# A change to a kernel

A Trainium2 kernel in raw Bass. Each change is traced through the code before it is run; then its result is given, and at the end why.

## The inputs

From the reference program:

~~~python
D_MODEL = 1024
BATCH = 1
SEQ = 512
DEPTH = 1
DEC_BATCH = 8
DEC_SEQ = 4
PAST_LEN = 256
PAGE_SIZE = 128
RET_HEADS = 4
RET_DK = 128
RET_DV = 128
RET_WIDTH = RET_HEADS * RET_DV
RET_CHUNK = 128
MOBA_HEADS = 8
MOBA_DH = 64
MOBA_WIDTH = MOBA_HEADS * MOBA_DH
MOBA_BLOCK = 256
MOBA_TOPK = 3
MOBA_QBLOCK = 128
N_GROUPS = 4
EXPERTS_PER_GROUP = 8
N_EXPERTS = N_GROUPS * EXPERTS_PER_GROUP
EXPERT_TOPK = 2
EXPERT_HIDDEN = 128
ALPHA = (2 * DEPTH) ** 0.25
BETA = (8 * DEPTH) ** -0.25
LN_EPS = 1e-5
W_IN = 4 * RET_WIDTH + 3 * MOBA_WIDTH + 2 * D_MODEL
kernel_name = "hybrid_retention_moba_hmoe_step"
F32 = jnp.float32
~~~

The reference program's inputs, by name, type and shape:

~~~text
x_prompt: float32 [1, 512, 1024]
x_sample: float32 [8, 4, 1024]
cache_k: float32 [1, 20, 128, 8, 64]
cache_v: float32 [1, 20, 128, 8, 64]
state_ret: float32 [1, 8, 4, 128, 128]
page_table: int32 [8, 2]
w_in: float32 [1, 1024, 5632]
b_merge: float32 [1, 2048]
gn_g: float32 [1, 512]
w_br_ret: float32 [1, 512, 1024]
w_br_moba: float32 [1, 512, 1024]
w_out: float32 [1, 1024, 1024]
ln1_g: float32 [1, 1024]
ln1_b: float32 [1, 1024]
w_router_group: float32 [1, 1024, 4]
b_router_group: float32 [1, 4]
w_router_expert: float32 [1, 4, 1024, 8]
b_router_expert: float32 [1, 4, 8]
w_exp_gate: float32 [1, 32, 1024, 128]
w_exp_up: float32 [1, 32, 1024, 128]
w_exp_down: float32 [1, 32, 128, 1024]
ln2_g: float32 [1, 1024]
ln2_b: float32 [1, 1024]
~~~

## The kernel

This version passes the check below. Parts that the changes do not touch are left out, as marked.

~~~python
from contextlib import ExitStack
import numpy as np
import concourse.bass as bass
from concourse import mybir
F32 = mybir.dt.float32
F32R = mybir.dt.float32r
I32 = mybir.dt.int32
U32 = mybir.dt.uint32
ALU = mybir.AluOpType
ACT = mybir.ActivationFunctionType
AX = mybir.AxisListType.X
P = 128
D = 1024
KD = D // P
NP, NS = 512, 32
T = NP + NS
HALF = T // 2
TT = NP // P + 1
SB, SL = 8, 4
PAST, PAGE = 256, 128
NPG = PAST // PAGE
RH, MH, DH = 4, 8, 64
G = 512
NE, NG, EPG = 32, 4, 8
CAP = 64
PAIRS = NE // 2
# ... lines 27 to 32 stand in the diff
GAMMAS = [1.0 - 2.0 ** (-5.0 - h) for h in range(RH)]
MK, RK, RV, RG, MV, MQ, RQ = range(7)
FM_OF = {MK: 0, RK: 1, MQ: 2, RQ: 3}
# ... lines 36 to 42 stand in the diff
    CO[_n] = (_o, _w)
    _o += _w
NCONST = _o
def constants():
    c = np.zeros((P, NCONST), np.float64)
    def put(name, rows, val):
        o, w = CO[name]
        c[:rows, o:o + w] = np.asarray(val, np.float64).reshape(rows, w)
# ... lines 51 to 54 left out
    put("iota", P, np.tile(p, (P, 1)))
# ... lines 56 to 58 left out
    put("slopes", P, np.tile(slopes, (P, 1)))
# ... lines 60 to 68 left out
    put("qdec_s", P, np.tile(np.stack([np.exp(g * (j % SL + 1)) for g in lg], 0)[None], (P, 1, 1)))
    put("kdec_s", NS, np.stack([ks * np.exp(g * (SL - 1 - j % SL)) for g in lg], 1))
    put("bcol", P, np.tile((np.arange(SB)[:, None] == j[None, :] // SL)[None], (P, 1, 1)))
# ... lines 72 to 75 left out
    put("pastbias", 2 * MH * SL, np.tile(slopes[q // SL][:, None] * (np.arange(PAST)[None, :] - (PAST + q % SL)[:, None]),
# ... lines 77 to 82 left out
    put("newbias", 2 * MH * SL, nb)
    put("i4", P, np.tile(np.arange(NG), (P, 1)))
# ... lines 85 to 91 stand in the diff
    return c.astype(np.float32)
class Chain:
    def __init__(self, eng, sem):
        self.eng, self.sem, self.n = eng, sem, 0
# ... lines 96 to 101 left out
    def link(self, ins):
        self.wait(self.mark(ins))
# ... lines 104 to 110 stand in the diff
        def sem(name):
            return ctx.enter_context(nc.semaphore(name))
        OM, TM = 0, 2560
        XT = TM + 5 * 2560
        FM = XT + KD * T
        RING = 5120
        EW = 3 * D
        ARENA = RING + 8 * EW
# ... lines 119 to 128 left out
        arena = sb("arena", [P, ARENA])
# ... lines 130 to 137 left out
        x_tm = tile3(0, TT, D)
        def expert(s):
            if s >= 8:
                return (cst[:, P:P + EW], scratch[:, 2048:2048 + EW],
                        w_ring[:, :, :].rearrange("p a n -> p (a n)")[:, 0:EW])[s - 8]
            at = RING + (s + 3) % 8 * EW
            return arena[:, at:at + EW]
        xa_hi, xa_lo = under(0, [("xa_hi", [P, KD, T]), ("xa_lo", [P, KD, T])])
        o_hi, = under(KD * T, [("o_hi", [P, KD, T])])
        work = sb("work", [P, 2 * KD * T])
        merged = work[:, 0:KD * T].rearrange("p (k t) -> p k t", k=KD)
        kv_s = work[:, 4352:8448].rearrange("p (u m n) -> p u m n", u=2, m=2)
        x1T = work[:, 4352:8704].rearrange("p (k t) -> p k t", k=KD)
        rst = work[:, 8448:8576]
        xg = work[:, 0:2048].rearrange("p (u n) -> p u n", u=2)
        xgT = work[:, 2048:4096].rearrange("p (u k t) -> p u k t", u=2, k=KD)
        yo = work[:, 4352:6400].rearrange("p (u n) -> p u n", u=2)
# ... lines 155 to 161 stand in the diff
        br = sb("br", [P, NG + NE])
        bm = sb("bm", [P, 16])
        w_hi0, w_lo0 = under(3072, [("w_hi0", [P, D]), ("w_lo0", [P, D])])
        w_hi, w_lo = [w_hi0, w_hi1], [w_lo0, w_lo1]
        scratch = sb("scratch", [P, 5120])
        small = sb("small", [P, 2, 5])
# ... lines 168 to 174 left out
        qds = scratch[:, 4864:4992].rearrange("p (h q) -> p h q", h=RH)
        sds = scratch[:, 4992:5120].rearrange("p (h q) -> p h q", h=RH)
        km = tile3(TM, 2, G, NS)
        SLOT_AT = [0, P, 3 * P, 6 * P, 10 * P]
        logit_s = w_ring[:, 2:4, :].rearrange("p a n -> p (a n)")
        pt_s = arena[:, TM + 1024:TM + 2560]
# ... lines 181 to 187 stand in the diff
        t_b = scratch[:, 1088:2176].rearrange("p (u t) -> p u t", u=2)
        ln_g = scratch[:, 0:1024]
        ln_b = scratch[:, 1024:2048]
        logs = scratch[:, 2048:2048 + TT * 36].rearrange("p (t n) -> p t n", t=TT)
        rtr = scratch[:, 2304:5120]
        oh_lo = work[:, 0:2 * TT * P].rearrange("p (n q) -> p n q", n=2 * TT)
        oh_hi = work[:, 2 * TT * P:2 * TT * (P + COLS)].rearrange("p (n q) -> p n q", n=2 * TT)
        nmax, ssum = small[:, 0], small[:, 1]
        gstat = sb("gstat", [P, RH * TT, 6])
        gmv = sb("gmv", [P, RH * TT, 2])
        gstd = sb("gstd", [P, RH * TT])
# ... lines 199 to 207 stand in the diff
        pt_i = sb("pt_i", [1, SB * NPG], I32)
        ps = ctx.enter_context(nc.psum_tensor("ps", [P, 8, 512], F32))
        def C(name, rows=P):
            o, w = CO[name]
            return cst[0:rows, o:o + w]
        ident = C("ident")
# ... lines 214 to 217 left out
        s_par = sem("parameters_loaded")
        s_cst = sem("constants_loaded")
# ... lines 220 to 227 stand in the diff
        s_proj = sem("proj_done")
        s_pev = sem("proj_evacuated")
# ... lines 230 to 278 left out
        s_var = sem("variance_ready")
        s_std = sem("std_ready")
        s_x1 = sem("x1_ready")
        s_x1s = sem("x1_stored")
# ... lines 283 to 291 left out
        s_idx = sem("slot_tokens_ready")
        s_nov = sem("overflow_count_ready")
        s_e = [sem(f"expert_loaded{s}") for s in range(8)]
        s_last = [sem(f"last_experts_loaded{s}") for s in range(3)]
        s_gx = [sem(f"tokens_gathered{u}") for u in range(2)]
        s_xt = sem("tokens_transposed")
        s_xc = sem("tokens_copied")
        s_gu = sem("gate_up_done")
# ... lines 300 to 303 left out
        s_dn = sem("down_done")
        s_ye = sem("expert_rows_evacuated")
        s_ys = [sem(f"expert_rows_stored{u}") for u in range(2)]
        s_ovi = sem("overflow_index_ready")
# ... lines 308 to 321 stand in the diff
        dm = sb("dm", [P, TT])[:]
        lohi = sb("lohi", [P, 2, 2, TT], I32)
# ... lines 324 to 367 left out
        def _(sp):
# ... lines 369 to 391 left out
            def pages(b, u):
                for pg in range(NPG):
                    r = sp.value_load(pt_i[0:1, bass.ds(b * NPG + pg, 1)], min_val=0, max_val=kT_pool.shape[0] - 1)
                    sp.dma_start(kv_s[:, u, 0, :].rearrange("p (c t) -> p c t", c=4)[:, :, pg * PAGE:(pg + 1) * PAGE],
                                 kT_pool[bass.ds(r, 1)].rearrange("o c p t -> p (o c) t")).then_inc(s_kv[u], 16)
                    sp.dma_start(kv_s[:, u, 1, pg * 512:(pg + 1) * 512],
                                 v_pool[bass.ds(r, 1)].rearrange("o p n -> p (o n)")).then_inc(s_kv[u], 16)
# ... lines 399 to 410 left out
            def store_pass(i, refill):
# ... lines 412 to 425 left out
                sp.dma_start(rpv[bass.ds(i, 1)].rearrange("o k v -> (o k) v"), rst).then_inc(s_rst, 16)
# ... lines 427 to 452 left out
            sp.dma_start(x_tm[:, 0:4, :], x_d[0:NP].rearrange("(t p) n -> p t n", p=P)).then_inc(s_x, 16)
            sp.dma_start(x_tm[0:NS, 4, :], x_d[NP:T]).then_inc(s_x, 16)
            sp.wait_ge(s_cb, 8)
            sp.wait_ge(s_mg, 10)
            sp.dma_start(ln_g, ln1_g.partition_broadcast(P)).then_inc(s_ln1, 16)
            sp.dma_start(ln_b, ln1_b.partition_broadcast(P)).then_inc(s_ln1, 16)
            for s in range(5):
                sp.dma_start(expert(s), experts_d[s]).then_inc(s_e[s], 16)
            sp.dma_start(expert(10), experts_d[NE - 1]).then_inc(s_last[2], 16)
            for t in range(TT):
                sp.wait_ge(s_x1, t + 1)
                rows = P if t < 4 else NS
                sp.dma_start(x1_d[t * P:t * P + rows], x_tm[0:rows, t, :]).then_inc(s_x1s, 16)
            sp.wait_ge(s_y, TT)
            for s in (5, 6, 7):
# ... lines 468 to 477 stand in the diff
                sp.dma_start(expert(8 + s), experts_d[NE - 3 + s]).then_inc(s_last[s], 16)
            with sp.Fori(0, 2) as i:
                for q in range(4):
                    sp.wait_ge(s_dn, 4 * i + q + 1)
# ... lines 482 to 494 stand in the diff
                with sp.Fori(0, nov) as i:
                    sp.wait_ge(s_dn, PAIRS + i)
                    for s in range(2):
# ... lines 498 to 505 stand in the diff
            sp.wait_ge(s_finl, 1)
            sp.dma_start(y_sample.rearrange("b l n -> (b l) n"), x_tm[0:NS, 4, :]).then_inc(s_out, 16)
            sp.wait_ge(s_sto[0], 64)
            sp.wait_ge(s_sto[1], 64)
            sp.wait_ge(s_x1s, 16 * TT)
# ... lines 511 to 513 left out
        def _(pe):
            mm = nc.tensor.matmul
# ... lines 516 to 534 left out
            pe.sem_inc(s_tr, 2)
            pe.sem_inc(s_s, nS)
            pe.sem_inc(s_t, nT)
            pe.sem_inc(s_o, nO)
            pe.sem_inc(s_gu, 1)
# ... lines 540 to 551 left out
            def turn(n, j):
# ... lines 553 to 558 left out
                tr(ps[0:NS, b + 1, 0:P], stage[:, j % 2, NP:T], P).then_inc(s_tr, 1)
# ... lines 560 to 573 left out
            def gate_half(i, q):
                u, half = q // 2, q % 2
# ... lines 576 to 579 left out
            with pe.Fori(0, 4) as i:
# ... lines 581 to 620 left out
                def products(jb):
# ... lines 622 to 632 left out
                    elif jb[0] == "samp":
                        u = jb[1]
                        pr = pt(SAMP, 3 * 2 * NS).rearrange("p (k q) -> p k q", k=3)[:, :, u * NS:(u + 1) * NS]
                        for c in range(4):
                            for src in range(NPG + 1):
                                for h in range(2):
                                    cols = slice(c * P + h * DH, c * P + (h + 1) * DH)
# ... lines 640 to 775 left out
            def turn_tokens(n, u, par):
                pe.wait_ge(s_gx[u], par)
                pe.wait_ge(s_xc, n)
# ... lines 779 to 781 left out
            def gate_up(slots, u, loaded):
# ... lines 783 to 788 left out
                m.then_inc(s_gu, 1)
# ... lines 790 to 792 left out
            def down(n, slots, u):
                pe.wait_ge(s_hc, n + 1)
                pe.wait_ge(s_ye, n + 1)
# ... lines 796 to 799 left out
                m.then_inc(s_dn, 1)
            pe.wait_ge(s_x1c, TT)
            pe.wait_ge(s_idx, 1)
            turn_tokens(0, 0, 16)
            def four_pairs(i):
                for q in range(4):
                    n, u = 4 * i + q, q % 2
                    pe.wait_ge(s_xc, n + 1)
# ... lines 808 to 820 left out
            nov = pe.value_load(ev_i[0:1, 2 * OVP:2 * OVP + 1], min_val=0, max_val=OVP)
            with pe.If(nov > 0):
                with pe.Fori(0, nov) as i:
                    pe.wait_ge(s_ovg, 16 * (i + 1))
                    pe.wait_ge(s_xc, PAIRS + 1 + i)
                    for k in range(KD):
                        m = tr(ps[:, k // 4, (k % 4) * P:(k % 4 + 1) * P], xg[:, 0, k * P:(k + 1) * P], P)
                    m.then_inc(s_xt, 1)
                    pe.wait_ge(s_xc, PAIRS + 2 + i)
                    gate_up((0, 1), 0, lambda s: (s_ovw, 32 * (i + 1)))
# ... lines 831 to 836 stand in the diff
            for q in range(XQ):
                act.dma_start(xT[:, q * KD // XQ:(q + 1) * KD // XQ, :], xT_d[:, q * KD // XQ:(q + 1) * KD // XQ, :]
                              ).then_inc(s_xT[q], 16)
            act.dma_start(ident, const_d[:, 0:P]).then_inc(s_id, 16)
# ... lines 841 to 845 left out
            act.sem_inc(s_pev, 2)
            act.sem_inc(s_ghe, 2)
            act.sem_inc(s_cgs, 2)
            act.sem_inc(s_tu, 1)
            def to_stage(i, copied):
                for j in range(4):
# ... lines 852 to 855 left out
                        act.wait_ge(s_fmc, n + 1)
                    A(stage[:, j % 2].rearrange("p (h c) -> p h c", h=2), ps[:, 2 * (j % 2):2 * (j % 2) + 2, 0:HALF],
# ... lines 858 to 866 stand in the diff
            act.wait_ge(s_trd, 2 + 16)
            A(rg_t[:, 0:4, :], rg_t[:, 0:4, :], ACT.Silu)
            A(rg_t[0:NS, 4, :], rg_t[0:NS, 4, :], ACT.Silu).then_inc(s_sig, 1)
            for g in (MQ, RQ):
                for j in range(4):
                    act.wait_ge(s_proj, 4 * g + j + 1)
                    A(fm[:, 4 * FM_OF[g] + j, :].rearrange("p (h c) -> p h c", h=2),
                      ps[:, 2 * (j % 2):2 * (j % 2) + 2, 0:HALF], ACT.Identity,
                      scale=DH ** -0.5 if g == MQ else 1.0).then_inc(s_pev, 1)
            act.wait_ge(s_par, 64)
            with act.Fori(0, 4) as i:
                def gate_copy(q):
                    u, half = q // 2, q % 2
                    act.wait_ge(s_gh, 4 * i + q + 1)
                    A(merged[:, bass.ds(2 * i + u, 1), half * HALF:(half + 1) * HALF].rearrange("p o n -> p (o n)"),
                      ps[:, q % 2, 0:HALF], ACT.Identity, bias=bm[:, bass.ds(2 * i + u, 1)]).then_inc(s_ghe, 1)
# ... lines 883 to 889 left out
                def copy_probs(jb):
                    act.wait_ge(s_t, nT * i + nT + T_IDX[jb] + 1)
                    if jb[0] == "moba":
                        act.wait_ge(s_o, before_in_slot(i, jb, O_IDX, nO))
                        w = P * (jb[2] + 1)
                        A(pt(jb, w), ps[:, TBANK, 0:w], ACT.Identity).then_inc(s_tu, 1)
                    else:
                        act.wait_ge(s_o, nO * i + O_IDX[("samp", 1)] + 1)
                        A(pt(jb, 6 * NS).rearrange("p (k q) -> p k q", k=3),
                          ps[:, TBANK, 0:3 * P].rearrange("p (k q) -> p k q", k=3)[:, :, 0:2 * NS],
                          ACT.Identity).then_inc(s_tu, 1)
# ... lines 901 to 917 left out
            A(xc_hi[:, :, :], xT, ACT.Identity).then_inc(s_xch, 1)
# ... lines 919 to 922 left out
            A(gs[0:NS, :, 4], gv[0:NS, :, 4, 1], ACT.Sqrt, bias=C("eps", NS)).then_inc(s_gsq, 1)
            act.wait_ge(s_rst, 80)
            for t in range(TT):
# ... lines 926 to 928 left out
                A(o_hi[:, 0:4, t * P:t * P + r], ps[:, b, :].rearrange("p (c n) -> p c n", c=4)[:, :, 0:r],
                  ACT.Identity).then_inc(s_otc, 1)
                if t < 4:
                    act.wait_ge(s_ot, 2 * t + 2)
                    A(o_hi[:, 4:8, t * P:(t + 1) * P], ps[:, b + 1, :].rearrange("p (c n) -> p c n", c=4),
                      ACT.Identity).then_inc(s_otc, 1)
                else:
                    act.wait_ge(s_ou, nO * 4 + 2)
                    A(o_hi[:, 4:8, NP:T], oTs[:, 4:8, :], ACT.Identity).then_inc(s_otc, 1)
            act.wait_ge(s_ghe, 2 + 16)
            A(work[:, 0:KD * T], work[:, 0:KD * T], ACT.Sigmoid).then_inc(s_gas, 1)
            for u in range(2):
                act.wait_ge(s_sto[u], 64)
            with act.Fori(0, 4) as i:
                for u in range(2):
                    act.wait_ge(s_cg, 2 * i + u + 1)
                    act.wait_ge(s_mg, 2 * i + u + 1)
                    A(gb_s[:, u].rearrange("p (h c) -> p h c", h=2), ps[:, 2 * u:2 * u + 2, 0:HALF], ACT.Sigmoid,
                      bias=bm[:, bass.ds(8 + 2 * i + u, 1)]).then_inc(s_cgs, 1)
            def std(n, r):
                act.wait_ge(s_var, n + 1)
                A(lsd[0:r, n:n + 1], lmv[0:r, n % 2, 1:2], ACT.Sqrt, bias=C("eps", r)).then_inc(s_std, 1)
            for t in range(TT):
# ... lines 952 to 954 left out
                for q in range(2):
                    m = A(x1T[:, 4 * q:4 * q + 4, t * P:t * P + r],
                          ps[:, 4 + q, :].rearrange("p (c n) -> p c n", c=4)[:, :, 0:r], ACT.Identity)
                m.then_inc(s_x1c, 1)
            act.wait_ge(s_gexp_i, 1)
# ... lines 960 to 969 stand in the diff
                    act.wait_ge(s_gu, n)
                for q in range(2):
                    m = A(xgT[:, u, 4 * q:4 * q + 4, :], ps[:, q, :].rearrange("p (c n) -> p c n", c=4), ACT.Identity)
                m.then_inc(s_xc, 1)
            def silu(n, u):
                act.wait_ge(s_gu, n + 2)
                A(sg[:, u], ps[:, 2 + u, 0:P], ACT.Silu).then_inc(s_sl, 1)
            def copy_hidden(n, u):
                act.wait_ge(s_ht, n + 1)
                A(hidT[:, u], ps[:, 2 + u, 2 * P:3 * P], ACT.Identity).then_inc(s_hc, 1)
            copy_tokens(0, 0)
            with act.Fori(0, 4) as i:
                for q in range(4):
                    n = 4 * i + q
                    act.wait_ge(s_h, n + 1)
# ... lines 985 to 990 stand in the diff
                with act.Fori(0, nov) as i:
# ... lines 992 to 1012 stand in the diff
                    pool.wait_ge(s_pev, n + 3)
                    pv.tensor_copy(fm[:, bass.ds(n, 1), :].rearrange("p o n -> p (o n)"), stage[:, j % 2]
# ... lines 1015 to 1023 left out
            pv.tensor_tensor(rg_t[0:NS, 4, :], rg_t[0:NS, 4, :], gng[0:NS], ALU.mult).then_inc(s_rg, 1)
            pool.wait_ge(s_rg, 1)
            pool.wait_ge(s_pev, 30)
            pool.wait_ge(s_trd, 22)
            pool.wait_ge(s_kst, 32)
            pv.tensor_tensor(qds, fm[:, 4 * FM_OF[RQ]:4 * FM_OF[RQ] + 4, NP:T],
# ... lines 1030 to 1036 stand in the diff
                    pv.tensor_copy(qz[DH * u:DH * (u + 1), u, :],
                                   fm[DH * u:DH * (u + 1), bass.ds(4 * FM_OF[MQ] + i, 1), 0:NP]
                                   .rearrange("p o n -> p (o n)")).then_inc(s_stg, 1)
# ... lines 1040 to 1059 left out
                pv.tensor_tensor(k_st, rk_t[:, 0:4, bass.ds(i * P, P)],
                                 C("kdec").rearrange("p (h t) -> p h t", h=RH)[:, bass.ds(i, 1), :]
                                 .rearrange("p o t -> p (o t)").unsqueeze(2).to_broadcast([P, 4, P]),
                                 ALU.mult).then_inc(s_stg, 1)
                pool.wait_ge(s_stg, 6 * i + 5)
                queries(1)
                pool.wait_ge(s_stg, 6 * i + 6)
            pool.wait_ge(s_xch, 1)
# ... lines 1068 to 1106 stand in the diff
            v = nc.vector
            ch = Chain(dve, dve_c)
            dve.sem_inc(s_trd, 2)
            dve.sem_inc(s_su, 2)
            dve.sem_inc(s_ou, 2)
            dve.sem_inc(s_mg, 2)
            dve.sem_inc(s_ye, 2)
# ... lines 1114 to 1122 stand in the diff
                dve.wait_ge(s_hi, split_before + 1)
                v.tensor_tensor(w_lo[b][:], w_ring[:, j, :], w_hi[b][:].bitcast(F32), ALU.subtract).then_inc(done, 1)
            split_weights(0, 0, 16, 0, s_sp)
            for q in range(XQ):
                k = slice(q * KD // XQ, (q + 1) * KD // XQ)
# ... lines 1128 to 1147 left out
            v.tensor_tensor(sds[0:NS], ps[0:NS, SBANK, 0:RH * NS].rearrange("p (h q) -> p h q", h=RH),
                            C("sdecay", NS).rearrange("p (h q) -> p h q", h=RH), ALU.mult).then_inc(s_ret, 1)
            dve.wait_ge(s_kst, 32)
            dve.wait_ge(s_rg, 1)
            with dve.Fori(0, 4) as i:
                def scores(jb):
# ... lines 1154 to 1156 left out
                    if jb[0] == "ret":
# ... lines 1158 to 1161 left out
                        v.tensor_tensor(sd[:, KT_OFF[kb]:KT_OFF[kb] + w], ps[:, bank, 0:w],
                                        C("decay").rearrange("p (h n) -> p h n", h=RH)[:, bass.ds(i, 1), 0:w]
                                        .rearrange("p o n -> p (o n)"), ALU.mult).then_inc(s_su, 1)
# ... lines 1165 to 1186 left out
                def invert(jb, r):
                    dve.wait_ge(s_exp, nT * i + T_IDX[jb] + 1)
                    sl_ = ssum[0:r, slot(jb):slot(jb) + 1]
                    v.reciprocal(sl_, sl_).then_inc(s_inv, 1)
# ... lines 1191 to 1259 left out
            for t in range(TT):
                r = P if t < 4 else NS
                b = 4 + 2 * (t % 2)
                for q in range(2):
                    dve.wait_ge(s_otc, 2 * t + q + 1)
                    o = (slice(None), slice(4 * q, 4 * q + 4), slice(t * P, t * P + r))
                    if q == 1 and t == 4:
                        src = oTs[:, 4:8, :]
                    else:
                        src = ps[:, b + q, :].rearrange("p (c n) -> p c n", c=4)[:, :, 0:r]
                    v.tensor_tensor(o_lo[o], src, o_hi[o].bitcast(F32), ALU.subtract).then_inc(s_olo, 1)
            def merge(n, u):
                dve.wait_ge(s_cgs, n + 3)
                dve.wait_ge(s_cb, n + 1)
                at = bass.ds(n, 1) if not isinstance(n, int) else slice(n, n + 1)
# ... lines 1275 to 1294 left out
            def row_stats(n, z, r):
                for q in range(2):
                    m = v.bn_stats(lst[0:r, n % 2, q, :], z[:, q * 512:(q + 1) * 512])
                ch.link(m)
                v.bn_aggr(lmv[0:r, n % 2], lst[0:r, n % 2].rearrange("p a b -> p (a b)")).then_inc(s_var, 1)
            def inverse_std(n, r):
                dve.wait_ge(s_std, n + 1)
                ch.link(v.reciprocal(lsd[0:r, n:n + 1], lsd[0:r, n:n + 1]))
# ... lines 1303 to 1319 left out
            tt_, ts_, tr_ = v.tensor_tensor, v.tensor_scalar, v.tensor_reduce
# ... lines 1321 to 1357 left out
            tt_(dgl, gl, bc(gmax, NG), ALU.subtract).then_inc(s_gexp_i, 1)
# ... lines 1359 to 1365 left out
            tt_(dm, m2, m1, ALU.subtract).then_inc(s_gexp_i, 1)
# ... lines 1367 to 1371 left out
            tt_(sel, s1.rearrange(flat), s2.rearrange(flat), ALU.add).then_inc(s_msk, 1)
# ... lines 1373 to 1409 left out
            for c in range(2):
                o = slice(c * TT, (c + 1) * TT)
                v.tensor_tensor(oh_lo[:, o], C("iota").unsqueeze(1).to_broadcast([P, TT, P]),
# ... lines 1413 to 1422 stand in the diff
            L(tr_(evs[0:1, 0:OVT], ev[0:1], AX, ALU.add))
            L(v.memset(ev_i[:], 0))
            L(ts_(ev_i[0:1, 0:OVT], evs[0:1, 0:OVT], float(NE - 1), None, ALU.min))
            L(ts_(evs[0:1, 32:32 + OVP], C("iota", 1)[:, 0:OVP], 2.0, incl[0:1, NE - 1:NE], ALU.mult, ALU.is_lt))
            L(tr_(evs[0:1, 50:51], evs[0:1, 32:32 + OVP], AX, ALU.add))
            v.tensor_copy(ev_i[0:1, 2 * OVP:2 * OVP + 1], evs[0:1, 50:51]).then_inc(s_nov, 1)
# ... lines 1429 to 1494 stand in the diff
    import concourse.bacc as bacc
    from concourse.bass_utils import run_bass_kernel_spmd
# ... lines 1497 to 1503 left out
    at = dict(zip((RQ, RK, RV, RG, MQ, MK, MV), range(0, 7 * G, G)))
# ... lines 1505 to 1532 left out
    outs = [(1, NP, D), (SB, SL, D), (1, 1, NP, MH, DH), (1, 1, NP, MH, DH), (1, 1, RH, P, P),
            (1, SB, SL, MH, DH), (1, SB, SL, MH, DH), (1, SB, RH, P, P)]
    nc = bacc.Bacc("TRN2", target_bir_lowering=False, num_devices=1)
    args = [nc.dram_tensor(n, a.shape, mybir.dt.from_np(a.dtype), kind="ExternalInput").ap()
# ... lines 1537 to 1543 stand in the diff
~~~

## The check

Each version is built for the chip and then run in the instruction-level simulator with its race detector on. The run must end, and the outputs must be finite and agree with the reference within bounds. A version can fail by a data race, a semaphore race, a deadlock, NaN or inf, wrong values, a read of memory that it has not written, or a refusal by the build. The simulator fills memory that was never written with NaN and refuses most reads of bytes that still belong to an earlier tile.

## Change 1, to the kernel above

~~~diff
--- before.py
+++ after.py
@@ -27,6 +27,8 @@
 OVT = (2 * T) // CAP + 1
 OVP = (OVT + 1) // 2
 COLS = PAIRS + OVP
+EMPTY = 4096
+ROWS = 2 * T + COLS
 ALPHA = 2.0 ** 0.25
 EPS = 1e-5
 BIG = 1e30
@@ -36,7 +38,7 @@
 _CW = [("ident", P), ("before", P), ("ones", P), ("iota", P), ("dist", 512), ("slopes", MH),
        ("decay", RH * 512), ("kdec", RH * 4), ("sdecay", RH * NS), ("qdec_s", RH * NS), ("kdec_s", RH),
        ("bcol", SB * NS), ("brow", SB), ("headmask", 4 * MH), ("pastbias", PAST), ("newbias", SB // 2 * NS),
-       ("i4", NG), ("i8", EPG), ("e64", NE), ("tokid", TT), ("valid", TT), ("iv", OVT), ("eps", 1)]
+       ("i4", NG), ("i8", EPG), ("e64", NE), ("tokid", 2 * TT), ("valid", TT), ("iv", OVT), ("eps", 1)]
 CO = {}
 _o = 0
 for _n, _w in _CW:
@@ -85,7 +87,7 @@
     put("i8", P, np.tile(np.arange(EPG), (P, 1)))
     put("e64", P, np.tile(CAP * np.arange(NE), (P, 1)))
     tok = p[:, None] + P * np.arange(TT)[None, :]
-    put("tokid", P, np.where(tok < T, tok, 0))
+    put("tokid", P, np.stack([np.where(tok < T, tok + c_ * T - EMPTY, 0) for c_ in range(2)], 1))
     put("valid", P, tok < T)
     put("iv", P, np.tile(np.arange(OVT), (P, 1)))
     put("eps", P, np.full((P, 1), EPS))
@@ -104,7 +106,7 @@
 def hybrid_step(nc, xT_d, x_d, w_tiles, w_out_d, w_router, b_router, b_merge, gn_g, ln1_g, ln1_b, ln2_g, ln2_b,
                 experts_d, kT_pool, v_pool, page_table, state_d, const_d,
                 y_prompt, y_sample, k_prompt, v_prompt, ret_prompt, k_sample, v_sample, ret_sample,
-                x1_d, slots_d):
+                x1_d, rows_d):
     with ExitStack() as ctx:
         def sb(name, shape, dt=F32):
             return ctx.enter_context(nc.sbuf_tensor(name, shape, dt))
@@ -155,7 +157,10 @@
         sg = work[:, 6400:6656].rearrange("p (u n) -> p u n", u=2)
         hid = work[:, 6656:6912].rearrange("p (u n) -> p u n", u=2)
         hidT = work[:, 6912:7168].rearrange("p (u n) -> p u n", u=2)
-        picked = work[:, 0:8192].rearrange("p (u c n) -> p u c n", u=4, c=2)
+        picked = arena[:, RING:RING + 2 * TT * D].rearrange("p (t c n) -> p t c n", t=TT, c=2)
+        dg = work[:, 7168:8192].rearrange("p (c t n) -> p c t n", c=2, t=4)
+        dgs = work[0:NS, 8192:8192 + 2 * NS].rearrange("p (c n) -> p c n", c=2)
+        scaled_id = work[:, 8256:8256 + P]
         w_ring = sb("w_ring", [P, 4, D])
         cst = sb("cst", [P, NCONST])
         wr = sb("wr", [P, KD, NG + NE])
@@ -181,7 +186,6 @@
         spare = FM + 16 * T
         kds = arena[0:NS, spare + 512:spare + 1024]
         oTs = tile3(spare + 1024, KD, NS)
-        zeros = scratch[:, 2048:3072]
         gng = arena[:, 2048:2048 + G]
         stage = scratch[:, 0:1088].rearrange("p (u t) -> p u t", u=2)
         gb_s = scratch[:, 0:1088].rearrange("p (u t) -> p u t", u=2)
@@ -199,9 +203,12 @@
         lst = sb("lst", [P, 2, 2, 6])
         lmv = sb("lmv", [P, 2, 2])
         lsd = sb("lsd", [P, 2 * TT])
-        lsh = sb("lsh", [P, 2 * TT])
         wts = sb("wts", [P, 2, TT])
         slot_i = sb("slot_i", [P, 2, TT], I32)
+        row_f = sb("row_f", [P, COLS])
+        past_f = sb("past_f", [P, COLS])
+        row_i = sb("row_i", [P, COLS], I32)
+        row_o = sb("row_o", [P, 1], I32)
         idx_i = sb("idx_i", [P, COLS], I32)
         idx_o = sb("idx_o", [P, 1], I32)
         ev_i = sb("ev_i", [1, 2 * OVP + 2], I32)
@@ -220,8 +227,6 @@
         s_pt = sem("page_table_loaded")
         s_kv = [sem(f"pages_loaded{u}") for u in range(2)]
         s_idle = sem("idle_written")
-        s_zero = sem("zeros_made")
-        s_z = sem("overflow_rows_cleared")
         s_rst = sem("head_state_stored")
         s_st = [sem(f"state_loaded{u}") for u in range(2)]
         s_sto = [sem(f"state_stored{u}") for u in range(2)]
@@ -308,14 +313,17 @@
         s_ovg = sem("overflow_gathered")
         s_ovw = sem("overflow_weights")
         s_ovs = sem("overflow_stored")
-        s_yg = [sem(f"rows_gathered{u}") for u in range(4)]
-        s_xa = sem("x1_scaled")
-        s_shift = sem("row_shift_ready")
-        s_nrm = sem("rows_normalised")
-        s_gain = sem("rows_scaled")
+        s_ovd = sem("overflow_row_done")
+        s_yl = sem("last_rows_evacuated")
+        s_row = sem("slot_rows_ready")
+        s_yg = [sem(f"rows_loaded{t}") for t in range(TT)]
+        s_dg = sem("weight_diagonals_ready")
+        s_fz = sem("rows_summed")
+        s_cen = sem("rows_centred")
+        s_rs = sem("row_scales_ready")
+        s_nrm = sem("rows_scaled")
         s_fin = sem("final_ready")
         s_finl = sem("final_sample_ready")
-        s_fru = sem("rows_used")
         block = ctx.enter_context(nc.Block())
         idle = sb("idle", [P, 1])
         dgl = sb("dgl", [P, TT, NG])[:]
@@ -468,10 +476,6 @@
                 sp.dma_start(expert(s), experts_d[s]).then_inc(s_e[s], 16)
             sp.dma_start(ln_g, ln2_g.partition_broadcast(P)).then_inc(s_ln2, 16)
             sp.dma_start(ln_b, ln2_b.partition_broadcast(P)).then_inc(s_ln2, 16)
-            yv = slots_d.rearrange("(c p) n -> c p n", p=P)
-            def store_pair(n, u):
-                sp.wait_ge(s_ye, n + 3)
-                sp.dma_start(yv[bass.ds(n, 1)].rearrange("o p n -> (o p) n"), yo[:, u]).then_inc(s_ys[u], 16)
             sp.wait_ge(s_nov, 1)
             sp.wait_ge(s_idx, 1)
             for s in (0, 1):
@@ -482,13 +486,10 @@
                     for s in (2 * q, 2 * q + 1):
                         sp.dma_start(expert(s), experts_d[bass.ds(8 * i + 8 + s, 1)].rearrange("o p n -> (o p) n")
                                      ).then_inc(s_e[s], 16)
-                    store_pair(4 * i + q, q % 2)
-            for q in range(8):
-                if q < 3:
-                    sp.wait_ge(s_dn, 8 + q + 1)
-                    for s in (2 * q, 2 * q + 1) if q < 2 else (4,):
-                        sp.dma_start(expert(s), experts_d[24 + s]).then_inc(s_e[s], 16)
-                store_pair(8 + q, q % 2)
+            for q in range(3):
+                sp.wait_ge(s_dn, 8 + q + 1)
+                for s in (2 * q, 2 * q + 1) if q < 2 else (4,):
+                    sp.dma_start(expert(s), experts_d[24 + s]).then_inc(s_e[s], 16)
             sp.wait_ge(s_nov, 1)
             nov = sp.value_load(ev_i[0:1, 2 * OVP:2 * OVP + 1], min_val=0, max_val=OVP)
             with sp.If(nov > 0):
@@ -498,8 +499,13 @@
                         e = sp.value_load(ev_i[0:1, bass.ds(2 * i + s, 1)], min_val=0, max_val=NE - 1)
                         sp.dma_start(expert(s), experts_d[bass.ds(e, 1)].rearrange("o p n -> (o p) n")
                                      ).then_inc(s_ovw, 16)
-                    sp.wait_ge(s_ye, PAIRS + i + 3)
-                    sp.dma_start(yv[bass.ds(PAIRS + i, 1)].rearrange("o p n -> (o p) n"), yo[:, 0]).then_inc(s_ovs, 16)
+            for u in range(2):
+                sp.wait_ge(s_ys[u], 16 * PAIRS // 2)
+            sp.wait_ge(s_ovd, nov + 1)
+            for t in range(TT):
+                r = P if t < 4 else NS
+                for c in range(2):
+                    sp.dma_start(picked[0:r, t, c], rows_d[c * T + t * P:c * T + t * P + r]).then_inc(s_yg[t], 16)
             for t in range(4):
                 sp.wait_ge(s_fin, t + 1)
                 sp.dma_start(y_prompt[0, t * P:(t + 1) * P, :], x_tm[:, t, :]).then_inc(s_out, 16)
@@ -831,6 +837,24 @@
                     turn_hidden(PAIRS + i, 0)
                     pe.wait_ge(s_ye, PAIRS + i + 2)
                     down(PAIRS + i, (0, 1), 0)
+            pe.wait_ge(s_dg, 1)
+            pe.wait_ge(s_yl, 1)
+            pe.wait_ge(s_ye, PAIRS + nov + 2)
+            for t in range(TT):
+                r = P if t < 4 else NS
+                b = 2 * (t % 4)
+                if t == 4:
+                    pe.wait_ge(s_cen, 1)
+                for half in range(2):
+                    cols = slice(half * 512, (half + 1) * 512)
+                    mm(ps[0:r, b + half, :], scaled_id[0:r, 0:r], x_tm[0:r, t, cols], start=True, stop=False)
+                pe.wait_ge(s_yg[t], 32)
+                for half in range(2):
+                    cols = slice(half * 512, (half + 1) * 512)
+                    for c in range(2):
+                        w = dg[:, c, t] if t < 4 else dgs[:, c]
+                        m = mm(ps[0:r, b + half, :], w, picked[0:r, t, c, cols], start=False, stop=c == 1)
+                m.then_inc(s_fz, 1)
         @block.scalar
         def _(act):
             A = nc.scalar.activation
@@ -858,9 +882,6 @@
                       ACT.Identity).then_inc(s_pev, 1)
             with act.Fori(0, 2) as i:
                 to_stage(i, True)
-            act.wait_ge(s_zero, 1)
-            act.dma_start(slots_d.rearrange("(c p) n -> p c n", p=P)[:, PAIRS:COLS, :],
-                          zeros.unsqueeze(1).to_broadcast([P, OVP, D])).then_inc(s_z, 16)
             act.wait_ge(s_fmc, 10)
             with act.Fori(2, 5) as i:
                 to_stage(i, False)
@@ -960,10 +981,12 @@
             A(dgl, dgl, ACT.Exp).then_inc(s_gexp, 1)
             act.wait_ge(s_gexp_i, 2)
             A(dm, dm, ACT.Exp).then_inc(s_gexp, 1)
-            act.wait_ge(s_x1s, 16 * TT)
-            for t in range(TT):
-                r = P if t < 4 else NS
-                A(x_tm[0:r, t, :], x_tm[0:r, t, :], ACT.Identity, scale=ALPHA).then_inc(s_xa, 1)
+            act.wait_ge(s_idx, 1)
+            for c in range(2):
+                for t in range(4):
+                    A(dg[:, c, t], ident, ACT.Identity, scale=wts[:, c, t:t + 1])
+                A(dgs[:, c], ident[0:NS, 0:NS], ACT.Identity, scale=wts[0:NS, c, 4:5])
+            A(scaled_id, ident, ACT.Identity, scale=ALPHA).then_inc(s_dg, 1)
             def copy_tokens(n, u):
                 act.wait_ge(s_xt, n + 1)
                 if not isinstance(n, int):
@@ -985,6 +1008,9 @@
                     silu(n, q % 2)
                     copy_tokens(n + 1, 1 - q % 2)
                     copy_hidden(n, q % 2)
+            act.wait_ge(s_dn, PAIRS)
+            act.wait_ge(s_ys[1], 16 * (PAIRS // 2 - 1))
+            A(yo[:, 1, 512:1024], ps[:, 7, :], ACT.Identity).then_inc(s_yl, 1)
             act.wait_ge(s_nov, 1)
             nov = act.value_load(ev_i[0:1, 2 * OVP:2 * OVP + 1], min_val=0, max_val=OVP)
             with act.If(nov > 0):
@@ -992,21 +1018,20 @@
                     copy_tokens(PAIRS + 1 + i, 0)
                     silu(PAIRS + i, 0)
                     copy_hidden(PAIRS + i, 0)
-            for t in range(TT + 1):
-                if t < TT:
-                    std(TT + t, P if t < 4 else NS)
-                if t > 0:
-                    r, n = (P if t - 1 < 4 else NS), TT + t - 1
-                    act.wait_ge(s_shift, t)
-                    A(x_tm[0:r, t - 1, :], x_tm[0:r, t - 1, :], ACT.Identity, bias=lsh[0:r, n:n + 1],
-                      scale=lsd[0:r, n:n + 1]).then_inc(s_nrm, 1)
+            for t in range(TT):
+                std(TT + t, P if t < 4 else NS)
+                if t < 4:
+                    act.wait_ge(s_cen, t + 1)
+                    act.wait_ge(s_rs, t + 1)
+                    A(x_tm[:, t, :], x_tm[:, t, :], ACT.Identity, scale=lsd[:, TT + t:TT + t + 1]).then_inc(s_nrm, 1)
         @block.gpsimd
         def _(pool):
             pv = nc.gpsimd
             ch = Chain(pool, pool_c)
             pool.sem_inc(s_fmc, 2)
             pool.sem_inc(s_idle, 1)
-            pv.memset(zeros, 0.0).then_inc(s_zero, 1)
+            pool.sem_inc(s_ovd, 1)
+            pv.memset(scratch[:, 2048:3072], 0.0)
             with pool.Fori(0, 2) as i:
                 for j in range(4):
                     n = 4 * i + j
@@ -1030,7 +1055,6 @@
                              C("qdec_s").rearrange("p (h q) -> p h q", h=RH), ALU.mult)
             pool.wait_ge(s_sp, 28)
             ch.link(pv.memset(logit_s[:, SLOT_AT[4]:SLOT_AT[4] + 3 * P], 0.0))
-            pool.wait_ge(s_z, 16)
             with pool.Fori(0, 4) as i:
                 def queries(u):
                     pool.wait_ge(s_s, nS * i + S_IDX[M(u, 3)] + 1)
@@ -1068,39 +1092,46 @@
             pv.tensor_tensor(xc_lo[:, :, :], xT, xc_hi[:, :, :].bitcast(F32), ALU.subtract).then_inc(s_xcl, 1)
             pool.wait_ge(s_x1s, 16 * TT)
             pool.wait_ge(s_idx, 1)
+            def gather(dst, at, done):
+                pv.indirect_dma_start(dst, None, x1_d, bass.IndirectOffsetOnAxis(at.bitcast(U32), 0),
+                                      bounds_check=T - 1, oob_is_err=False).then_inc(done, 16)
+            def scatter(at, src, done):
+                pv.indirect_dma_start(rows_d, bass.IndirectOffsetOnAxis(at.bitcast(U32), 0), src, None,
+                                      bounds_check=ROWS - 1, oob_is_err=False).then_inc(done, 16)
+            def send_rows(n):
+                pool.wait_ge(s_ye, n + 3)
+                if n == PAIRS - 1:
+                    pool.wait_ge(s_yl, 1)
+                scatter(row_i[:, n:n + 1], yo[:, n % 2], s_ys[n % 2])
             for n in range(PAIRS + 1):
                 if n >= 2:
                     pool.wait_ge(s_xt, n - 1)
-                pv.indirect_dma_start(xg[:, n % 2], None, x1_d,
-                                      bass.IndirectOffsetOnAxis(idx_i[:, n:n + 1].bitcast(U32), 0)
-                                      ).then_inc(s_gx[n % 2], 16)
+                gather(xg[:, n % 2], idx_i[:, n:n + 1], s_gx[n % 2])
+                if n == 3:
+                    pool.wait_ge(s_row, 1)
+                if n >= 4:
+                    send_rows(n - 4)
+            for n in range(PAIRS - 3, PAIRS):
+                send_rows(n)
             pool.wait_ge(s_nov, 1)
             nov = pool.value_load(ev_i[0:1, 2 * OVP:2 * OVP + 1], min_val=0, max_val=OVP)
             with pool.If(nov > 0):
                 with pool.Fori(0, nov) as i:
                     pool.wait_ge(s_xt, PAIRS + 1 + i)
                     pool.wait_ge(s_ovi, i + 1)
-                    pool.wait_ge(s_idle, i + 1)
+                    pool.wait_ge(s_idle, 2 * i + 1)
+                    pool.wait_ge(s_ovd, i + 1)
                     pv.tensor_tensor(idle[:], C("eps"), C("eps"), ALU.add).then_inc(s_idle, 1)
-                    pv.indirect_dma_start(xg[:, 0], None, x1_d, bass.IndirectOffsetOnAxis(idx_o[:].bitcast(U32), 0)
-                                          ).then_inc(s_ovg, 16)
-            pool.wait_ge(s_ys[0], 16 * PAIRS // 2 + 16)
-            pool.wait_ge(s_ys[1], 16 * PAIRS // 2 + 16)
-            pool.wait_ge(s_ovs, nov * 16 + 16)
-            pool.wait_ge(s_gu, PAIRS + nov + 1)
-            pool.wait_ge(s_xc, PAIRS + 1 + nov)
-            pool.wait_ge(s_idle, nov + 1)
-            pv.tensor_tensor(idle[:], C("eps"), C("eps"), ALU.add)
-            for t in range(TT):
-                r = P if t < 4 else NS
-                if t == 4:
-                    pool.wait_ge(s_fru, 1)
-                for c in range(2):
-                    pv.indirect_dma_start(picked[0:r, t % 4, c], None, slots_d,
-                                          bass.IndirectOffsetOnAxis(slot_i[0:r, c, t:t + 1].bitcast(U32), 0)
-                                          ).then_inc(s_yg[t % 4], 16)
+                    gather(xg[:, 0], idx_o[:], s_ovg)
+                    pool.wait_ge(s_ye, PAIRS + i + 3)
+                    pool.wait_ge(s_idle, 2 * i + 2)
+                    pv.tensor_tensor(idle[:], C("eps"), C("eps"), ALU.add).then_inc(s_idle, 1)
+                    scatter(row_o[:], yo[:, 0], s_ovs)
+                    pool.wait_ge(s_ovs, 16 * (i + 1))
+                    pool.wait_ge(s_idle, 2 * i + 3)
+                    pv.tensor_tensor(idle[:], C("eps"), C("eps"), ALU.add).then_inc(s_ovd, 1)
             for t in range(TT - 1):
-                pool.wait_ge(s_gain, t + 1)
+                pool.wait_ge(s_nrm, t + 1)
                 pv.tensor_tensor(x_tm[:, t, :], x_tm[:, t, :], ln_b, ALU.add).then_inc(s_fin, 1)
         @block.vector
         def _(dve):
@@ -1114,9 +1145,6 @@
             dve.sem_inc(s_cbu, 1)
             dve.sem_inc(s_h, 1)
             dve.sem_inc(s_rst, 16)
-            dve.sem_inc(s_ys[0], 16)
-            dve.sem_inc(s_ys[1], 16)
-            dve.sem_inc(s_ovs, 16)
             def split_weights(b, j, loaded, split_before, done):
                 dve.wait_ge(s_w[j], loaded)
                 v.tensor_copy(w_hi[b][:], w_ring[:, j, :]).then_inc(s_hi, 1)
@@ -1413,10 +1441,18 @@
                                 lof[:, c].unsqueeze(2).to_broadcast([P, TT, P]), ALU.is_equal)
                 L(v.tensor_tensor(oh_hi[:, o], C("iota")[:, 0:COLS].unsqueeze(1).to_broadcast([P, TT, COLS]),
                                   hif[:, c].unsqueeze(2).to_broadcast([P, TT, COLS]), ALU.is_equal))
-                v.tensor_tensor(oh_hi[:, o], oh_hi[:, o], C("tokid").unsqueeze(2).to_broadcast([P, TT, COLS]),
+                v.tensor_tensor(oh_hi[:, o], oh_hi[:, o],
+                                C("tokid")[:, c * TT:(c + 1) * TT].unsqueeze(2).to_broadcast([P, TT, COLS]),
                                 ALU.mult).then_inc(s_oh, 1)
             dve.wait_ge(s_ohu, 1)
-            v.tensor_copy(idx_i[:], ps[:, 6, 256:256 + COLS]).then_inc(s_idx, 1)
+            held = ps[:, 6, 256:256 + COLS]
+            ts_(row_f[:], held, float(EMPTY), None, ALU.add)
+            L(ts_(past_f[:], held, float(T - EMPTY), float(T), ALU.is_ge, ALU.mult))
+            L(tt_(past_f[:], row_f[:], past_f[:], ALU.subtract))
+            L(ts_(past_f[0:1], past_f[0:1], float(T - 1), None, ALU.min))
+            v.tensor_copy(idx_i[:], past_f[:]).then_inc(s_idx, 1)
+            L(v.scalar_tensor_tensor(row_f[0:1], C("iota", 1)[:, 0:COLS], float(2 * T), row_f[0:1], ALU.add, ALU.min))
+            v.tensor_copy(row_i[:], row_f[:]).then_inc(s_row, 1)
             i1 = incl[0:1]
             L(tt_(ev[0:1], i1.unsqueeze(1).to_broadcast([1, OVT, NE]),
                   C("iv", 1).unsqueeze(2).to_broadcast([1, OVT, NE]), ALU.is_le))
@@ -1429,66 +1465,66 @@
             def hidden(n, u):
                 dve.wait_ge(s_sl, n + 1)
                 v.tensor_tensor(hid[:, u], sg[:, u], ps[:, 2 + u, P:2 * P], ALU.mult).then_inc(s_h, 1)
-            def expert_rows(n, u, free):
+            def expert_rows(n, u, free, halves=2):
                 dve.wait_ge(s_dn, n + 1)
                 free()
-                for q in range(2):
+                for q in range(halves):
                     m = v.tensor_copy(yo[:, u, q * 512:(q + 1) * 512], ps[:, 4 + 2 * u + q, :])
                 m.then_inc(s_ye, 1)
             def four_pairs(i):
                 for q in range(4):
                     n, u = 4 * i + q, q % 2
                     hidden(n, u)
-                    if not (isinstance(n, int) and n == 0):
-                        expert_rows(n - 1, 1 - u, lambda: dve.wait_ge(s_ys[1 - u], 16 * (2 * i + (q - 1) // 2 + 1)))
+                    if isinstance(n, int) and n == 0:
+                        continue
+                    def stored():
+                        if not (isinstance(n, int) and n < 3):
+                            dve.wait_ge(s_ys[1 - u], 16 * (2 * i + (q - 1) // 2))
+                    expert_rows(n - 1, 1 - u, stored)
             four_pairs(0)
             with dve.Fori(1, 4) as i:
                 four_pairs(i)
-            expert_rows(PAIRS - 1, 1, lambda: dve.wait_ge(s_ys[1], 16 * (PAIRS // 2)))
+            expert_rows(PAIRS - 1, 1, lambda: dve.wait_ge(s_ys[1], 16 * (PAIRS // 2 - 1)), halves=1)
             dve.wait_ge(s_nov, 1)
             nov = dve.value_load(ev_i[0:1, 2 * OVP:2 * OVP + 1], min_val=0, max_val=OVP)
             with dve.If(nov > 0):
                 with dve.Fori(0, nov) as i:
+                    dve.wait_ge(s_ovd, i + 1)
+                    v.tensor_copy(row_o[:], row_i[:, bass.ds(PAIRS + i, 1)])
                     v.tensor_copy(idx_o[:], idx_i[:, bass.ds(PAIRS + i, 1)]).then_inc(s_ovi, 1)
                     hidden(PAIRS + i, 0)
                     def free():
-                        dve.wait_ge(s_ys[0], 16 * PAIRS // 2 + 16)
-                        dve.wait_ge(s_ovs, 16 * i + 16)
+                        dve.wait_ge(s_ys[0], 16 * PAIRS // 2)
+                        dve.wait_ge(s_ovd, i + 1)
                     expert_rows(PAIRS + i, 0, free)
-            def weigh(t):
+            def final_stats(t):
                 r = P if t < 4 else NS
-                z = x_tm[0:r, t, :]
-                dve.wait_ge(s_xa, t + 1)
-                dve.wait_ge(s_yg[t % 4], 32 * (t // 4 + 1))
-                for c in range(2):
-                    m = v.scalar_tensor_tensor(z, picked[0:r, t % 4, c], wts[0:r, c, t:t + 1], z, ALU.mult, ALU.add)
-                    if c == 0:
-                        L(m)
-                m.then_inc(s_fru, 1)
-                dve.wait_ge(s_fru, t + 1)
-                row_stats(TT + t, z, r)
-            def shift(t):
-                r, n = (P if t < 4 else NS), TT + t
-                inverse_std(n, r)
-                v.scalar_tensor_tensor(lsh[0:r, n:n + 1], lmv[0:r, n % 2, 0:1], -1.0,
-                                       lsd[0:r, n:n + 1], ALU.mult, ALU.mult).then_inc(s_shift, 1)
-            def gain(t):
+                n, b = TT + t, 2 * (t % 4)
+                dve.wait_ge(s_fz, t + 1)
+                for q in range(2):
+                    m = v.bn_stats(lst[0:r, n % 2, q, :], ps[0:r, b + q, :])
+                L(m)
+                v.bn_aggr(lmv[0:r, n % 2], lst[0:r, n % 2].rearrange("p a b -> p (a b)")).then_inc(s_var, 1)
+            def centre(t):
                 r = P if t < 4 else NS
-                dve.wait_ge(s_nrm, t + 1)
-                v.tensor_tensor(x_tm[0:r, t, :], x_tm[0:r, t, :], ln_g[0:r], ALU.mult).then_inc(s_gain, 1)
+                n, b = TT + t, 2 * (t % 4)
+                dve.wait_ge(s_var, n + 1)
+                for q in range(2):
+                    cols = slice(q * 512, (q + 1) * 512)
+                    m = v.scalar_tensor_tensor(x_tm[0:r, t, cols], ps[0:r, b + q, :], lmv[0:r, n % 2, 0:1],
+                                               ln_g[0:r, cols], ALU.subtract, ALU.mult)
+                m.then_inc(s_cen, 1)
+                dve.wait_ge(s_std, n + 1)
+                v.reciprocal(lsd[0:r, n:n + 1], lsd[0:r, n:n + 1]).then_inc(s_rs, 1)
             dve.wait_ge(s_ln2, 32)
             for t in range(TT):
-                weigh(t)
-                if t > 0:
-                    shift(t - 1)
-                if t > 1:
-                    gain(t - 2)
-            shift(TT - 1)
-            gain(TT - 2)
-            gain(TT - 1)
-            dve.wait_ge(s_gain, TT)
+                final_stats(t)
+                centre(t)
+            dve.wait_ge(s_cen, TT)
+            dve.wait_ge(s_rs, TT)
             z = x_tm[0:NS, TT - 1, :]
-            v.tensor_tensor(z, z, ln_b[0:NS], ALU.add).then_inc(s_finl, 1)
+            v.scalar_tensor_tensor(z, z, lsd[0:NS, 2 * TT - 1:2 * TT], ln_b[0:NS], ALU.mult, ALU.add
+                                   ).then_inc(s_finl, 1)
 def kernel(x_prompt, x_sample, cache_k, cache_v, state_ret, page_table, w_in, b_merge, gn_g, w_br_ret, w_br_moba,
            w_out, ln1_g, ln1_b, w_router_group, b_router_group, w_router_expert, b_router_expert, w_exp_gate,
            w_exp_up, w_exp_down, ln2_g, ln2_b):
@@ -1537,7 +1573,7 @@
             for n, a in arrays.items()]
     args += [nc.dram_tensor(f"out_{n}", s, F32, kind="ExternalOutput").ap() for n, s in enumerate(outs)]
     args.append(nc.dram_tensor("x1_rows", (T, D), F32, kind="Internal").ap())
-    args.append(nc.dram_tensor("slot_rows", (COLS * P, D), F32, kind="Internal").ap())
+    args.append(nc.dram_tensor("token_rows", (ROWS, D), F32, kind="Internal").ap())
     hybrid_step(nc, *args)
     r = run_bass_kernel_spmd(nc, [arrays], core_ids=[0])
     return tuple(r.results[0][f"out_{n}"] for n in range(len(outs)))
~~~

### Trace

1. Hunks in order.
 - Constants: `EMPTY = 4096`, `ROWS = 2*T + COLS`; `tokid` grows to 2*TT columns, biased by `-EMPTY` and by `c_*T`.
 - DRAM: `slots_d` becomes `rows_d`, one row per (choice, token).
 - SBUF: `picked` moves to `arena`; `dg`, `dgs`, `scaled_id` lie in `work`; `zeros`, `lsh` go; `row_f`, `past_f`, `row_i`, `row_o` come.
 - Semaphores: `s_zero`, `s_z`, `s_xa`, `s_shift`, `s_gain`, `s_fru` go; `s_ovd`, `s_yl`, `s_row`, `s_dg`, `s_fz`, `s_cen`, `s_rs` come; `s_yg` has 5.
 - sp: expert-row stores go; `picked` loads come.
 - PE: a final weighted sum in PSUM banks 0-7.
 - ACT: clearing DMA and x1 scaling go; diagonals, half of pair 15's copy and a scale come.
 - Pool: bounded gathers, scatters.
 - DVE: row numbers, stats from PSUM, centring; preset increments of `s_ys`, `s_ovs` go.

2. Sizes. T=544, OVT=18, OVP=9, COLS=25, ROWS=1113. `expert(8)` overwrites `cst[:, 128:3200]`. ident, before, ones, iota, dist, slopes, decay and kdec end at 3096; sdecay reaches 3224. `tokid`, `iv` and `eps` lie beyond 3200 and `ident` below 128, so the wider `tokid` moves nothing into the overwritten span.
 The new late read of `C("iota", 1)` precedes the DVE work that signals `s_nov`, and sp waits `s_nov` before that load. SBUF growth is about 300 bytes per partition; the total cannot be formed.

3. Row arithmetic. An empty slot has held=0: row_f=4096, past_f=544, idx=3552. Token 5, c=0: held=-4091, row 5; -4091 >= -3552 is false, so idx=5. Token 5, c=1: held=-3547, row 549; the test is true, so idx=5. Token 543, c=0 gives -3553, just below the limit, so it is correct.
 Partition 0 empties become idx 543 and row `min(4096, 1088+n)`, at most 1112 = `ROWS - 1`. Other empties fall outside `bounds_check` and are skipped with `oob_is_err=False`. The DVE reads follow `L` links: the first unlinked `row_f` write is older than the linked `past_f` one.
 The matmul producing `held` is left out; its operands are F32 views here.

4. Skipped gather rows: does `xg` hold unwritten bytes? `xg` is `work[0:2048]`, over `merged` and then `oh_lo` and `oh_hi`. ACT's Sigmoid wrote all of `work[:, 0:KD*T]`, so the bytes are initialised and finite. Stale `oh_hi` values near -4096 can enter an empty slot, but only a few per row, and that slot's output is not scattered. A finite value does no harm in the transpose.

5. Unwritten DRAM rows: each of the 1088 (choice, token) pairs has a slot in the 16 main columns or the `nov` overflow columns, and each column is scattered. sp loads rows up to 1087 only, so the 25 dump rows are never read.

6. Scatter counts. `s_ye` starts at 2. `send_rows(n)` waits n+3: pair 0 needs 3, pair 7 needs 10, pair 15 needs 18 and also `s_yl`. The loop sends 0..12 at n=4..16, then 13, 14, 15.
 Reuse of `yo`: row m waits `16*(2*i + (q-1)//2)` = 16*(m//2). For m=2 that is 16, for m=7 (i=2, q=0) 48, for m=15 it is 112. Each equals completion of pair m-2. Rows 0 and 1 skip it. Only one DMA per `s_ys` semaphore is in flight, so the Trainium skill's warning in the DMA page about two DMAs filling one count does not bite.

7. Deadlock on Pool? At n=4 `send_rows(0)` needs DVE rows 0, made after `hidden(1)`, which needs gathers 0 and 1. At n=16 rows 12 need `hidden(13)`; gather 16 is already issued. Row m needs scatter m-2, issued at step m+2, whose wait needs only older rows. ACT's wait of 112 needs pair 13, sent without ACT's later work. The cycle does not form. `s_row` is signalled by DVE soon after `s_idx`, independent of Pool.

8. Pair 15 split: DVE copies bank 6 (`halves=1`), ACT bank 7 after `s_dn` 16 and `s_ys[1]` 112. Different banks and different halves of `yo[:, 1]`. Overflow uses `u=0`, banks 4 and 5 for `down`, so ACT's read of bank 7 has no writer until the final sum, which waits `s_yl`.

9. Overflow. `s_ovd` starts at 1. Trip i=0: DVE waits 1, writes `row_o` then `idx_o` with `s_ovi`; in-order DVE makes `row_o` complete too. Pool waits `s_idle` 1, `s_ovd` 1; idle reaches 2; gather; `s_ye` 19; idle reaches 3; scatter; `s_ovs` 16; then `s_ovd` 2. Trip 1 waits `s_idle` 3, `s_ovd` 2, and DVE also waits 2 before rewriting `row_o`. sp waits `nov + 1`. Counts agree, also at nov=0.

10. `picked` covers arena 5120..15360, after `x_tm` (0..5120), over experts 5, 6, 7 and part of 0. sp writes after `s_ys` 128 on both and `s_ovd` nov+1, which follow every `s_ye`, hence every `s_dn` and every PE read of those weights.

11. `dg` (7168..8192), `dgs`, `scaled_id` (8256..8384) overlie `x1T`, but not `yo`, `sg`, `hid`, `hidT` (to 7168). ACT writes after `s_idx`, which follows the router's use of `x1T` by PE. Is `wts` ready? The DVE lines from the one-hot loop to the end of the kernel are printed and do not write it, so its write is earlier in DVE order than the signalling copy.

12. Final PSUM. PE at t=0 writes banks 0 and 1. Their last reader, ACT's `copy_tokens(16)`, precedes `copy_hidden(15)`, whose `s_hc` PE waited on in `down(15)`. Banks 2 and 3 close through the same wait and DVE's `s_h`. Banks 4 to 7 close through `s_ye` nov+18 and `s_yl`. Each group has its own bank and one `start`. t=4 reuses banks 0 and 1 after `s_cen` 1, meaning centring of t=0 has read them. Stationary shapes 128×128 and 32×32 fit their rows; `s_yg[t]` 32 covers both loads.

13. Normalisation. DVE writes `x_tm` only after `s_fz` t+1, so PE has read it; the x1 stores are ordered by Pool's `s_x1s` wait before any scatter. `scalar_tensor_tensor` has one PSUM tensor, one SBUF tensor and a pointer scalar, within the Trainium skill's PSUM limit of one PSUM input. `s_var` n+1 (6 at t=0, 10 at t=4) comes before the mean is read. DVE waits `s_std` n+1 before the reciprocal, so `lmv[:, n%2]` is free two trips later. ACT scales after `s_cen` and `s_rs`; Pool adds `ln_b` after `s_nrm`; t=4 is finished by DVE after both reach 5. The formula is (z-mean)*g*rstd+b.

14. The removed `s_zero`/`s_z` pair: does the bare memset of `scratch[:, 2048:3072]` race later writers? Its reader DMA is gone. Later users were ordered behind Pool's wait for that DMA, ahead of its main loop, and those Pool signals still follow the memset in Pool order. Each Q7 core takes instructions in order and completion joins all eight, so later Pool completions cover it.

15. Concurrent scatters of neighbouring pairs write `rows_d` with no wait between them. Their real rows are distinct by step 3, dump rows included. A detector that took the whole DRAM tensor for each scatter would object; the printed code cannot decide that.

16. Weighing: no certain fault appears. The riskiest access is the sp read of `rows_d` behind indirect scatters, closed by `sp.wait_ge(s_ys[u], 16 * PAIRS // 2)` and `sp.wait_ge(s_ovd, nov + 1)`. A data race reported between scatters is the residual. The forecast is a pass.

Verdict before the run: it passes the check (chance of passing: 77 in 100).

### Result

The version passed the check. It also gave the right result on a Trainium2 chip.

## Why change 1 passed

A near version was refused by the build:

~~~text
ValueError: I-3682: Engine Pool is invalid for TensorScalarPtr instruction. Must be DVE. A scalar_tensor_tensor runs only on the Vector engine (DVE), and the compiler refuses the program. Use nc.vector.scalar_tensor_tensor
  line 1564, in kernel: hybrid_step(nc, *args)
  line 1021, in hybrid_step: @block.gpsimd
  line 1122, in _: pv.scalar_tensor_tensor(x_tm[:, t, :], x_tm[:, t, :], lsd[:, TT + t:TT + t + 1], ln_b,
~~~

From that version to this one (the hunks that bear on the fault; 6 others are left out):

~~~diff
--- before.py
+++ after.py
@@ -321,4 +322,5 @@
         s_cen = sem("rows_centred")
         s_rs = sem("row_scales_ready")
+        s_nrm = sem("rows_scaled")
         s_fin = sem("final_ready")
         s_finl = sem("final_sample_ready")
@@ -1019,4 +1021,8 @@
             for t in range(TT):
                 std(TT + t, P if t < 4 else NS)
+                if t < 4:
+                    act.wait_ge(s_cen, t + 1)
+                    act.wait_ge(s_rs, t + 1)
+                    A(x_tm[:, t, :], x_tm[:, t, :], ACT.Identity, scale=lsd[:, TT + t:TT + t + 1]).then_inc(s_nrm, 1)
         @block.gpsimd
         def _(pool):
@@ -1112,14 +1120,18 @@
                     pool.wait_ge(s_xt, PAIRS + 1 + i)
                     pool.wait_ge(s_ovi, i + 1)
-                    pool.wait_ge(s_idle, i + 1)
+                    pool.wait_ge(s_idle, 2 * i + 1)
+                    pool.wait_ge(s_ovd, i + 1)
                     pv.tensor_tensor(idle[:], C("eps"), C("eps"), ALU.add).then_inc(s_idle, 1)
                     gather(xg[:, 0], idx_o[:], s_ovg)
                     pool.wait_ge(s_ye, PAIRS + i + 3)
+                    pool.wait_ge(s_idle, 2 * i + 2)
+                    pv.tensor_tensor(idle[:], C("eps"), C("eps"), ALU.add).then_inc(s_idle, 1)
                     scatter(row_o[:], yo[:, 0], s_ovs)
+                    pool.wait_ge(s_ovs, 16 * (i + 1))
+                    pool.wait_ge(s_idle, 2 * i + 3)
+                    pv.tensor_tensor(idle[:], C("eps"), C("eps"), ALU.add).then_inc(s_ovd, 1)
             for t in range(TT - 1):
-                pool.wait_ge(s_cen, t + 1)
-                pool.wait_ge(s_rs, t + 1)
-                pv.scalar_tensor_tensor(x_tm[:, t, :], x_tm[:, t, :], lsd[:, TT + t:TT + t + 1], ln_b,
-                                        ALU.mult, ALU.add).then_inc(s_fin, 1)
+                pool.wait_ge(s_nrm, t + 1)
+                pv.tensor_tensor(x_tm[:, t, :], x_tm[:, t, :], ln_b, ALU.add).then_inc(s_fin, 1)
         @block.vector
         def _(dve):
~~~

The version could most easily have broken in the last normalisation, where scaling by the inverse deviation and adding `ln_b` are shared among engines. In the near version Pool did both in one `pv.scalar_tensor_tensor(x_tm[:, t, :], ...)`. The build refused it: "Engine Pool is invalid for TensorScalarPtr instruction. Must be DVE". That rule comes from the message.

Here ACT scales with `A(x_tm[:, t, :], x_tm[:, t, :], ACT.Identity, scale=lsd[:, TT + t:TT + t + 1]).then_inc(s_nrm, 1)`, a per-partition scale that the ScalarE page allows. Pool keeps only `pv.tensor_tensor(x_tm[:, t, :], x_tm[:, t, :], ln_b, ALU.add)`, whose operands are all SBUF. The `scalar_tensor_tensor` calls that remain in the printed lines go through `v`, the Vector engine.

The split needs order. ACT waits `s_cen` and `s_rs` at t + 1, so the centred row and the reciprocal exist; Pool waits `s_nrm` at t + 1. Row 4 stays on DVE behind `dve.wait_ge(s_cen, TT)` and `dve.wait_ge(s_rs, TT)`. The near version's overflow loop on Pool (`s_idle`, `s_ovd`, `s_ovs`) also differs, but its message is silent on that.

The trace in hindsight. The forecast was right. Step 13 follows the deciding path: "ACT scales after `s_cen` and `s_rs`; Pool adds `ln_b` after `s_nrm`". It checks order and DVE's operands, but not whether Pool may run its instruction, which is where the near version failed.

Step 12 is false where it says "Their last reader, ACT's `copy_tokens(16)`": that holds for nov = 0. With overflow the last is `copy_tokens(16 + nov)`, closed by the `s_hc` wait of the last `down`.

The counts in steps 2, 3, 6, 9 and 10 recount correctly. Step 14 rested on left-out lines for the later users of `scratch`. The pass settles step 15's doubt for these inputs: the detector did not object to the scatters, and the chip result was right.

To carry over. When a fused elementwise step is placed on or moved between engines, check that each engine accepts that instruction (the message allows `scalar_tensor_tensor` on DVE only), then check the waits that join the split halves.
